# A change to a kernel

A Trainium2 kernel in Tile for eight cores. Each change is traced through the code before it is run; then its result is given, and at the end why.

## The inputs

From the reference program:

~~~python
D_MODEL = 1024
BATCH = 1
SEQ = 256
DEPTH = 2
GRID_W = 64
CTX_LEN = 256
EPS = 1e-6
N_MOD = 6
SSD_EXPAND = 2
D_INNER = SSD_EXPAND * D_MODEL
SSD_HEAD_DIM = 64
SSD_HEADS = D_INNER // SSD_HEAD_DIM
SSD_GROUPS = 8
D_STATE = 128
CONV_K = 5
CHUNK = 128
GN = SSD_GROUPS * D_STATE
CONV_CH = D_INNER + 2 * GN
SSD_IN = D_INNER + CONV_CH + 2 * SSD_HEADS
Q_HEADS = 16
KV_HEADS = 4
Q_PER_KV = Q_HEADS // KV_HEADS
HEAD_DIM = 64
Q_W = Q_HEADS * HEAD_DIM
KV_W = KV_HEADS * HEAD_DIM
WINDOW = 128
BLOCK = 128
ROPE_BASE = 10000.0
AXIS_DIM = HEAD_DIM // 2
ROPE_FREQS = AXIS_DIM // 2
D_FF = 2816
N_EXPERTS = 8
TOP_K = 2
D_FF_EXPERT = 3584
N_SSD = (DEPTH + 1) // 2
N_ATTN = DEPTH // 2
N_DENSE = (DEPTH + 1) // 2
N_MOE = DEPTH // 2
kernel_name = 'hybrid_ssd_swa_moe_dit_block'
F32 = jnp.float32
~~~

The reference program's inputs, by name, type and shape, before any split over the cores:

~~~text
x: bfloat16 [1, 256, 1024]
c: bfloat16 [1, 1024]
ctx: bfloat16 [1, 256, 1024]
c_ctx: bfloat16 [1024]
w_mod: bfloat16 [2, 1024, 6144]
b_mod: bfloat16 [2, 6144]
norm1_w: bfloat16 [2, 1024]
norm2_w: bfloat16 [2, 1024]
ssd_w_in: bfloat16 [1, 1024, 6208]
ssd_conv_w: bfloat16 [1, 5, 4096]
ssd_conv_b: bfloat16 [1, 4096]
ssd_dt_bias: bfloat16 [1, 2, 32]
ssd_a_log: bfloat16 [1, 2, 32]
ssd_d: bfloat16 [1, 2, 32]
ssd_norm_w: bfloat16 [1, 2048]
ssd_w_out: bfloat16 [1, 2048, 1024]
attn_w_qkv: bfloat16 [1, 1024, 1536]
attn_b_qkv: bfloat16 [1, 1536]
attn_sink: bfloat16 [1, 16]
attn_w_o: bfloat16 [1, 1024, 1024]
attn_b_o: bfloat16 [1, 1024]
ffn_w1: bfloat16 [1, 1024, 2816]
ffn_w3: bfloat16 [1, 1024, 2816]
ffn_w2: bfloat16 [1, 2816, 1024]
moe_router: bfloat16 [1, 1024, 8]
moe_w1: bfloat16 [1, 8, 1024, 3584]
moe_w3: bfloat16 [1, 8, 1024, 3584]
moe_w2: bfloat16 [1, 8, 3584, 1024]
final_norm_w: bfloat16 [1024]
~~~

## The kernel

This version passes the check below. Parts that the changes do not touch are left out, as marked.

~~~python
import numpy as np
from concourse import mybir
import concourse.bass as bass
BF = mybir.dt.bfloat16
F16 = mybir.dt.float16
F32 = mybir.dt.float32
I32 = mybir.dt.int32
ACT = mybir.ActivationFunctionType
ALU = mybir.AluOpType
AX = mybir.AxisListType
PSUM = bass.MemoryType.PSUM
ALL = ("core_a", "core_b", "hbm")
G8 = [list(range(8))]
EPS = 1e-6
def input_shard_spec():
    return {
        "w_mod": (None, None, ALL),
        "b_mod": (None, ALL),
        "norm2_w": (None, ALL),
        "ssd_dt_bias": (None, None, ALL),
        "ssd_a_log": (None, None, ALL),
        "ssd_d": (None, None, ALL),
# ... lines 23 to 49 left out
def kernel(tc, ins, outs):
    nc = tc.nc
    V, S, P, T, Y = nc.vector, nc.scalar, nc.gpsimd, nc.tensor, nc.sync
    pid = nc.partition_id()
    pools = []
    def pool(**kw):
        cm = tc.tile_pool(**kw)
        p = cm.__enter__()
        pools.append(cm)
        return p
    def unpool():
        pools.pop().__exit__(None, None, None)
    cst = pool(name="cst", bufs=1)
# ... lines 63 to 65 left out
    def slot(i, dt=BF, name="slot"):
        return big.tile([128, 4096], dt, name=f"{name}{i}", tag=f"s{i}")
    def pa(shape, dt=F32, name="pa"):
        return ps.tile(shape, dt, name=name, tag="a")
    def pe_(shape, dt=F32, name="pe"):
        return ps.tile(shape, dt, name=name, tag="e", bufs=2)
    def pc(shape, dt=F32, name="pc"):
        return ps.tile(shape, dt, name=name, tag="c", bufs=2)
    def after(inst, dep):
        if dep is not None:
            tc.add_manual_dep(
                inst.ins, dep.ins.name,
                mybir.DependencyInfo(mybir.DependencyClass.Sync, mybir.DependencyReason.DATA),
                reason="pace")
    def warm(src, n, dep=None):
        p = pe_([128, 256])
        for _ in range(n):
            after(T.matmul(p[:], lhsT=idh[:], rhs=src, start=True, stop=True), dep)
    def exchange(*ops):
        with tc.collective(replica_groups=G8, shared_outs=[o[1] for o in ops], sems=len(ops)) as cc:
            incs = []
            for sem, (kind, out, in_) in zip(cc.sems, ops):
                kw = dict(repeat="R p f -> S p R f") if kind == "ag" else dict(rearrange="R p S f -> S p R f")
                incs.append(cc.remote_dma_broadcast_einops(out, in_, remote_sem=sem, **kw))
            for sem, inc, (kind, out, in_) in zip(cc.sems, incs, ops):
                cc.wait_inc(sem, inc, acquire=[out])
    onesf = cst.tile([128, 128], F32, name="onesf")
    P.memset(onesf[:], 1.0)
    idf = cst.tile([128, 128], F32, name="idf")
    P.affine_select(out=idf[:], in_=onesf[:], compare_op=ALU.is_equal, fill=0.0, base=0,
                    pattern=[[-1, 128]], channel_multiplier=1)
    rowsA = cst.tile([64, 128], BF, name="rowsA")
    rowsB = cst.tile([64, 128], BF, name="rowsB")
# ... lines 99 to 108 left out
    S.dma_start(out=rowsA[37:39, :], in_=ins["norm2_w"][:, :])
    S.dma_start(out=rowsA[39:40, :], in_=ins["final_norm_w"][:].unsqueeze(0))
    S.dma_start(out=rowsA[36:37, :], in_=n1v[bass.ds(pid, 1), :])
    S.dma_start(out=rowsB[4:6, :], in_=cb[bass.ds(pid * 2, 2), :])
    S.dma_start(out=rowsB[6:8, :].unsqueeze(1), in_=cb[16:32, :].rearrange("(a r) f -> a r f", a=2)[:, bass.ds(pid, 1), :])
    for t in range(2):
        S.dma_start(out=rowsB[8 + 5 * t:13 + 5 * t, :].unsqueeze(1), in_=cw[:, bass.ds(pid * 2 + t, 1), :])
        S.dma_start(out=rowsB[18 + 5 * t:23 + 5 * t, :].unsqueeze(1), in_=cw[:, bass.ds(pid + 16 + 8 * t, 1), :])
    dtb = cst.tile([128, 8], BF, name="dtb")
    alog = cst.tile([128, 8], BF, name="alog")
# ... lines 119 to 122 left out
    Dd = cst.tile([128, 2, 2], BF, name="Dd")
# ... lines 124 to 130 left out
    def load_wm(w, l):
        v = ins["w_mod"][l].rearrange("(h k p) n -> h p k n", h=2, p=128)
        return [Y.dma_start(out=w[h][:, 0:3072].rearrange("p (k n) -> p k n", k=4), in_=v[h]) for h in range(2)]
# ... lines 134 to 144 left out
    idb = cst.tile([128, 128], BF, name="idb")
    V.tensor_copy(idb[:], idf[:])
    idh = cst.tile([128, 128], F16, name="idh")
    V.tensor_copy(idh[:], idf[:])
    epsc = cst.tile([128, 1], F32, name="epsc")
    V.memset(epsc[:], EPS)
    onesb = cst.tile([128, 128], BF, name="onesb")
    V.memset(onesb[:], 1.0)
    triU = cst.tile([128, 128], F32, name="triU")
    P.affine_select(out=triU[:], in_=onesf[:], compare_op=ALU.is_ge, fill=0.0, base=0,
                    pattern=[[1, 128]], channel_multiplier=-1)
    triL = cst.tile([128, 128], F32, name="triL")
    P.affine_select(out=triL[:], in_=onesf[:], compare_op=ALU.is_ge, fill=0.0, base=0,
                    pattern=[[-1, 128]], channel_multiplier=1)
    maskU = cst.tile([128, 128], BF, name="maskU")
    V.tensor_scalar(maskU[:], triU[:], -1.0, 1e30, op0=ALU.add, op1=ALU.mult)
    maskL = cst.tile([128, 128], BF, name="maskL")
    V.tensor_scalar(maskL[:], triL[:], -1.0, 1e30, op0=ALU.add, op1=ALU.mult)
    km = cst.tile([48, 8], F32, name="km")
# ... lines 164 to 167 left out
    rt = cst.tile([128, 390], BF, name="rt")
# ... lines 169 to 172 left out
    o48 = cst.tile([128, 48], BF, name="o48")
# ... lines 174 to 177 left out
    O48 = cst.tile([128, 128], BF, name="O48")
    P.memset(O48[:], 0.0)
    V.tensor_copy(O48[0:48, :], op48[:])
    bdm = cst.tile([6, 2, 128], F32, name="bdm")
    bd6 = cst.tile([6, 2], F32, name="bd6")
# ... lines 183 to 185 left out
    on6 = cst.tile([6, 128], F32, name="on6")
    on1 = cst.tile([6, 1], F32, name="on1")
# ... lines 188 to 190 left out
    for s in range(2):
        t = cst.tile([128, 6], F32, name=f"st6_{s}")
# ... lines 193 to 196 left out
    cA = cst.tile([128, 40], F32, name="cA")
    V.tensor_copy(cA[:], rpa[:, 0:40])
    ex = cst.tile([128, 16], F32, name="ex")
# ... lines 200 to 202 left out
    sc = cst.tile([128, 16], F32, name="sc")
    V.tensor_tensor(sc[:], cA[:, 0:16], ex[:], op=ALU.mult)
    chl = cst.tile([128, 8, 4], F16, name="chl")
# ... lines 206 to 208 left out
    MA = [cst.tile([128, 8, 12], F32, name=f"MA{l}") for l in range(2)]
    mod = cst.tile([128, 2, 6, 2], F32, name="mod")
    def MAv(l):
        return MA[l][:].rearrange("p r (b t) -> p (r b) t", t=2).rearrange("p (m s) t -> p m s t", m=6)
    def mods(l, w):
        mp = pc([128, 6, 4])
        for b in range(6):
            for k in range(8):
                T.matmul(mp[:, b, :], lhsT=w[k // 4][:, k % 4 * 768 + b * 128:k % 4 * 768 + b * 128 + 128], rhs=chl[:, k, :],
                         start=(k == 0), stop=(k == 7))
        tmp = nt.tile([128, 6, 2], F32, name="mtmp")
        V.tensor_tensor(tmp[:], mp[:, :, 2:4], cA[:, 16 + 6 * l:22 + 6 * l].unsqueeze(2).broadcast_to([128, 6, 2]), op=ALU.add)
        send = nt.tile([128, 6, 2], F32, name="msend")
        sd_ = V.tensor_tensor(send[:], mp[:, :, 0:2], tmp[:], op=ALU.add)
        exchange(("ag", MA[l][:], send[:].rearrange("p b t -> p (b t)")))
        V.tensor_copy(mod[:, l].unsqueeze(2), MAv(l)[:, :, bass.ds(pid, 1), :])
        return sd_
    sgs, marks = [], []
    for q in range(2):
        t = cst.tile([128, 256], F16, name=f"sgs{q}")
        P.memset(t[:], 0.0)
        sgs.append(t)
    def zeros(shape, dt, name):
        t = cst.tile(shape, dt, name=name)
        P.memset(t[:], 0.0)
        return t
    def shift6(l, m, name):
        t = cst.tile([128, 8, 6], F16, name=name)
        V.memset(t[:, :, 0:2], 0.0)
        V.tensor_copy(t[:, :, 2:6].rearrange("p k (t d) -> p k t d", t=2), MAv(l)[:, m].unsqueeze(3).broadcast_to([128, 8, 2, 2]))
        return t
    def wshift(sh, wk, n, out, add=None):
        p = pa([128, n])
        for k in range(8):
            T.matmul(p[0:6, :], lhsT=sh[:, k, :], rhs=wk(k), start=(k == 0), stop=(k == 7))
        if add is None:
            V.tensor_copy(out[0:6], p[0:6, :])
        else:
            V.tensor_tensor(out[0:6], p[0:6, :], add, op=ALU.add)
    ssq = cst.tile([128, 4], F32, name="ssq")
    for c in range(4):
        jk = nt.tile([128, 1024], BF, name="jk", bufs=1)
# ... lines 251 to 253 left out
    def stat_post(sums, s, n=2, need_shift=True):
        ln = nt.tile([128, 2], F32, name="ln")
        S.activation(ln[:], sums, ACT.Ln, bias=epsc[:], scale=1.0 / 1024)
        S.activation(st6[s][:, 0:2], ln[:], ACT.Exp, scale=-0.5)
        S.activation(st6[s][:, 2 + 2 * s:4 + 2 * s], ln[:], ACT.Exp, scale=0.5)
        tp = pc([128, 128])
        T.transpose(tp[0:6, :], st6[s][:], idf[:])
        bd = nt.tile([6, 256], F32, name="bd")
        marks.append(V.tensor_tensor(bd[:].rearrange("p (c t) -> p c t", c=2), tp[0:6, :].unsqueeze(1).broadcast_to([6, 2, 128]), bdm[:], op=ALU.mult))
        sg = sgs[s]
        V.tensor_copy(sg[0:6, :], bd[:])
        rp = pa([128, 256])
        T.matmul(rp[:], lhsT=on6[:], rhs=bd[:], start=True, stop=True)
        rb = nt.tile([128, 256], F32, name="rb")
        V.tensor_copy(rb[:], rp[:])
        return rb, sg
    mile_m = mods(0, wm0)
    after(Y.dma_start(out=wdv, in_=win[:, :, 6144:6208]), mile_m)
    after(Y.dma_start(out=wiv[:, :, 256:384], in_=win[:, :, bass.ds(pid * 128 + 4096, 128)]), mile_m)
    after(Y.dma_start(out=wiv[:, :, 384:512], in_=win[:, :, bass.ds(pid * 128 + 5120, 128)]), mile_m)
    after(Y.dma_start(out=wiv[:, :, 0:256], in_=win[:, :, bass.ds(pid * 256 + 2048, 256)]), mile_m)
    after(Y.dma_start(out=wzv, in_=win[:, :, bass.ds(pid * 256, 256)]), mile_m)
    gm1 = cst.tile([128, 8, 2], F32, name="gm1")
    mile_a = V.scalar_tensor_tensor(gm1[:], MAv(0)[:, 1], 1.0, cA[:, 28:36].unsqueeze(2).broadcast_to([128, 8, 2]),
                                    op0=ALU.add, op1=ALU.mult)
    sh1 = shift6(0, 0, "sh1")
    gxA = slot(5, F16, "gxA")
    gx = gxA[:].rearrange("p (k n) -> p k n", k=8)
    for k2 in range(4):
# ... lines 283 to 286 left out
        for j in range(2):
            for s in range(2):
# ... lines 289 to 291 left out
                if j == 0:
                    S.mul(o, i, gm1[:, k, s:s + 1])
                else:
                    V.tensor_scalar(o, i, gm1[:, k, s:s + 1], None, op0=ALU.mult)
    for d in range(2):
        V.tensor_copy(wd8[:, :, 4 * d:4 * d + 4], wdv[:, :, bass.ds(pid * 4 + 32 * d, 4)])
    ws1 = zeros([128, 776], F16, "ws1")
    wshift(sh1, lambda k: wd8[:, k, :], 8, ws1[:, 768:776])
    wshift(sh1, lambda k: wiv[:, k, :], 512, ws1[:, 0:512])
    wshift(sh1, lambda k: wzv[:, k, :], 256, ws1[:, 512:768])
    post1 = [stat_post(ssq[:, 2 * s:2 * s + 2], s) for s in range(2)]
    rs1 = cst.tile([128, 4], F32, name="rs1")
    for s in range(2):
        V.tensor_copy(rs1[:, 2 * s:2 * s + 2], st6[s][:, 0:2])
    def paced(**kw):
        after(Y.dma_start(**kw), mile_a)
    for i in load_wm(wm1, 1):
        after(i, mile_a)
    woT = slot(8, name="wo")
    wo = woT[:, 0:2048].rearrange("p (k f) -> p k f", k=16)
    paced(out=wo, in_=ins["ssd_w_out"][0].rearrange("(k p) f -> p k f", p=128))
    fw1T, fw3T, fw2T = slot(9, name="fw1"), slot(10, name="fw3"), slot(11, name="fw2")
    w1 = fw1T[:, 0:2816].rearrange("p (k f) -> p k f", k=8)
    w3 = fw3T[:, 0:2816].rearrange("p (k f) -> p k f", k=8)
    w2 = fw2T[:, 0:3072].rearrange("p (k f) -> p k f", k=3)
    paced(out=w1, in_=ins["ffn_w1"][0].rearrange("(k p) f -> p k f", p=128))
    paced(out=w3, in_=ins["ffn_w3"][0].rearrange("(k p) f -> p k f", p=128))
    paced(out=w2[:, 0:2, :], in_=ins["ffn_w2"][0, 0:256, :].rearrange("(k p) f -> p k f", p=128))
    paced(out=w2[0:96, 2, :], in_=ins["ffn_w2"][0, 256:352, :])
    qkvT = slot(12, name="qkv")
    wq = qkvT[:, 0:1024].rearrange("p (k f) -> p k f", k=8)
    wk = qkvT[:, 1024:2048].rearrange("p (k f) -> p k f", k=8)
# ... lines 324 to 330 left out
    paced(out=wao, in_=ins["attn_w_o"][0].rearrange("(k p) f -> p k f", p=128))
    tab = nc.inline_tensor(rope_tables(), name="rope_tab")
    rope = cst.tile([128, 512], F32, name="rope")
    paced(out=rope[:], in_=tab[:])
    sink = cst.tile([128, 2], BF, name="sink")
    paced(out=sink[:], in_=ins["attn_sink"][0].partition_broadcast(128))
# ... lines 337 to 341 left out
    rw = cst.tile([128, 8], BF, name="rw")
# ... lines 343 to 347 left out
    def load(i, t, dep=None):
        if i < 14:
            g = i // 2 * 512
            d = Y.dma_start(out=t[:].rearrange("p (k f) -> p k f", k=8), in_=(m1v if i % 2 == 0 else m3v)[:, :, g:g + 512])
        else:
            g = (i - 14) * 4
            d = Y.dma_start(out=t[:].rearrange("p (k f) -> p k f", k=4), in_=m2v[:, g:g + 4, :])
        after(d, dep)
    def prefetch(slots, dep=None):
        for sl in slots:
            t = slot(sl, name="moe")
            load(len(pieces), t, dep)
            pieces.append(t)
    prefetch([0, 1, 2], mile_a)
    xr = cst.tile([128, 512], F32, name="xr")
    xown = cst.tile([128, 4, 128], BF, name="xown")
    after(V.tensor_copy(xown[:], xtv[:, :, bass.ds(pid * 128, 128)]), mile_a)
    xp = pa([128, 4, 128], BF)
    for c in range(4):
        T.transpose(xp[:, c, :], xown[:, c, :], idb[:])
    V.tensor_copy(xr[:], xp[:].rearrange("p c f -> p (c f)"))
    rpb = pa([128, 64], BF)
    T.transpose(rpb[:], rowsB[:], idb[0:64, 0:64])
    cB = cst.tile([128, 32], F32, name="cB")
    V.tensor_copy(cB[:], rpb[:, 0:32])
    sd = pool(name="sd", bufs=1)
    dtp = pc([128, 4, 8])
    for c in range(4):
        for k in range(8):
            T.matmul(dtp[:, c, :], lhsT=gx[:, k, c * 128:c * 128 + 128], rhs=wd8[:, k, :], start=(k == 0), stop=False)
        T.matmul(dtp[:, c, :], lhsT=post1[c // 2][1][:, c % 2 * 128:c % 2 * 128 + 128], rhs=ws1[:, 768:776], start=False, stop=True)
    dv = sd.tile([128, 4, 8], F32, name="dv")
    for c in range(4):
        V.scalar_tensor_tensor(dv[:, c, :], dtp[:, c, :], rs1[:, c:c + 1], dtb[:], op0=ALU.mult, op1=ALU.add)
    Ab = sd.tile([128, 8], F32, name="Ab")
    S.activation(Ab[:], alog[:], ACT.Exp)
    V.tensor_scalar(Ab[:], Ab[:], -1.0, None, op0=ALU.mult)
    da = sd.tile([128, 4, 8], F32, name="da")
    S.activation(da[:], dv[:], ACT.Abs)
    S.activation(da[:], da[:], ACT.Exp, scale=-1.0)
    S.activation(da[:], da[:], ACT.Ln, bias=1.0)
    dt = sd.tile([128, 4, 8], F32, name="dt")
    V.scalar_tensor_tensor(dt[:], dv[:], 0.0, da[:], op0=ALU.max, op1=ALU.add)
    at = sd.tile([128, 4, 8], F32, name="at")
    V.tensor_tensor(at[:], dt[:], Ab[:].unsqueeze(1).broadcast_to([128, 4, 8]), op=ALU.mult)
    ldt = sd.tile([128, 4, 8], F32, name="ldt")
    V.tensor_scalar(ldt[:], dt[:], 1e-30, None, op0=ALU.max)
    S.activation(ldt[:], ldt[:], ACT.Ln)
    cp = pc([128, 2, 4, 8])
    T.matmul(cp[:, 1], lhsT=onesf[:], rhs=at[:], start=True, stop=True)
    T.matmul(cp[:, 0, :, 0:4], lhsT=triU[:], rhs=at[:, :, 0:4], start=True, stop=True)
    T.matmul(cp[:, 0, :, 4:8], lhsT=triL[:], rhs=at[:, :, 4:8], start=True, stop=True)
    tot = sd.tile([128, 4, 8], F32, name="tot")
    V.tensor_copy(tot[:], cp[:, 1])
    cum = sd.tile([128, 2, 4, 8], F32, name="cum")
# ... lines 403 to 409 left out
    r1 = sd.tile([128, 2, 32], F32, name="r1")
# ... lines 411 to 419 left out
    Rall = sd.tile([48, 512], BF, name="Rall")
    V.tensor_copy(Rall[:], rrp[:, 1].rearrange("p c f -> p (c f)"))
    Lt = sd.tile([128, 512], BF, name="Lt")
    P.memset(Lt[:], 0.0)
    S.copy(Lt[0:48, :], rrp[:, 0].rearrange("p c f -> p (c f)"))
    Rm = [sd.tile([128, 8, 256], BF, name=f"Rm{s}", tag=f"Rm{s}") for s in range(2)]
    for s in range(2):
# ... lines 427 to 430 left out
    tc8 = sd.tile([128, 8], F32, name="tc8")
    V.tensor_tensor(tc8[:], tot[:, 0, :], tot[:, 1, :], op=ALU.add)
    tl = sd.tile([128, 2, 8], F32, name="tl")
    V.tensor_tensor(tl[:], tc8[:].unsqueeze(1).broadcast_to([128, 2, 8]), cum[:, 0, 0:2, :], op=ALU.subtract)
    chain_end = S.activation(tl[:], tl[:], ACT.Exp)
    diag = sd.tile([128, 24, 128], BF, name="diag")
    Ddf = sd.tile([128, 4], F32, name="Ddf")
    after(V.tensor_copy(Ddf[:], Dd[:].rearrange("p d t -> p (d t)")), mile_a)
    for t in (10, 11, 12, 13, 14, 15, 16, 17, 18, 19, 0, 1, 2, 3, 4, 5, 6, 7, 8, 9, 20, 21, 22, 23):
        after(V.tensor_scalar(diag[:, t, :], idb[:], cB[:, 8 + t:9 + t] if t < 20 else Ddf[:, t - 20:t - 19], None, op0=ALU.mult),
              mile_a)
    cvs, xss = [], []
    for s in range(2):
        cv = sd.tile([128, 4, 260], F16, name=f"cv{s}")
        V.memset(cv[:, :, 0:2], 0.0)
        V.memset(cv[:, :, 258:260], 0.0)
        cvs.append(cv)
        xss.append(sd.tile([128, 4, 256], F16, name=f"xs{s}"))
    def proj(wv_, c0, wsc, s):
        p = pa([128, 2, 256])
        for j in range(2):
            for k in range(8):
                T.matmul(p[:, j, :], lhsT=wv_[:, k, c0 + j * 128:c0 + j * 128 + 128], rhs=gx[:, k, s * 256:s * 256 + 256],
                         start=(k == 0), stop=False)
            T.matmul(p[:, j, :], lhsT=ws1[:, wsc + j * 128:wsc + j * 128 + 128], rhs=post1[s][1][:], start=False, stop=True)
        return p
    def rbc(rb, n):
        return rb[:].unsqueeze(1).broadcast_to([128, n, 256])
    E = {}
    last_exp = None
    def decay(s, tab):
        for d in range(2):
            for jc in range(2):
                full = (jc == d)
                n = 256 if full else 128
                i0 = 0 if full else 128 * (1 - d)
                dj = jc * 128 - i0
                c = 2 * s + jc
                w = 2 if full else 4
                e = sd.tile([128, 4, n], F16, name=f"E{s}{d}{jc}")
                for h in range(0, 4, w):
                    hd = d * 4 + h
                    sp = pe_([128, w, n])
                    T.matmul(sp[:], lhsT=Lt[:, c * 128:c * 128 + 128], rhs=Rm[s][:, hd:hd + w, i0:i0 + n], start=True, stop=False)
                    T.matmul(sp[:, :, dj:dj + 128], lhsT=idb[:],
                             rhs=(maskU if d == 0 else maskL)[:].unsqueeze(1).broadcast_to([128, w, 128]), start=False, stop=True)
                    after(S.activation(e[:, h:h + w, :], sp[:], ACT.Exp), tab)
                E[s, d, jc] = e
    ea = sd.tile([128, 8, 256], F16, name="ea")
    zss = [sd.tile([128, 2, 256], F32, name=f"zs{s}") for s in range(2)]
    def inputs(s, dep):
        cv, xs = cvs[s], xss[s]
        for t in (2, 0):
            p = proj(wiv, t * 128, t * 128, s)
            V.tensor_tensor(cv[:, t:t + 2, 2:258], p[:], rbc(post1[s][0], 2), op=ALU.mult)
        zp = sd.tile([128, 2, 256], F32, name="zp")
        p = proj(wzv, 0, 512, s)
        V.tensor_tensor(zp[:], p[:], rbc(post1[s][0], 2), op=ALU.mult)
        for t2 in (2, 0):
            p = pa([128, 2, 256])
            for t in (t2, t2 + 1):
                for k in range(5):
                    T.matmul(p[:, t - t2, :], lhsT=diag[:, t * 5 + k, :], rhs=cv[:, t, k:k + 256], start=(k == 0), stop=(k == 4))
            for t in (t2, t2 + 1):
                after(S.activation(xs[:, t, :], p[:, t - t2, :], ACT.Silu, bias=cB[:, 4 + t:5 + t]), dep)
        a = S.activation(zss[s][:], zp[:], ACT.Silu)
        after(a, dep)
        return a
    def table_after(a):
        i = S.preload_act_table_set("natural_log_exp_and_others")
        after(i, a)
        return i
    stt = sd.tile([128, 2, 256], F16, name="stt")
    cs = sd.tile([128, 8, 256], F16, name="cs", tag="Rm0")
    gA = [slot(13, F16, "gA"), slot(14, F16, "gB")]
    def segment_in(s):
        xs, zs = xss[s], zss[s]
        for jc in range(2):
            p = pa([128, 256])
            T.matmul(p[:], lhsT=xs[:, 2, jc * 128:jc * 128 + 128], rhs=xs[:, 3, :], start=True, stop=True)
            cbt = sd.tile([128, 256], F16, name=f"cb{jc}")
            V.tensor_copy(cbt[:], p[:])
            e, o = E[s, jc, jc], E[s, 1 - jc, jc]
            ed = e[:, :, jc * 128:jc * 128 + 128]
            V.tensor_tensor(ed, ed, o[:], op=ALU.add)
            V.tensor_tensor(e[:], e[:], cbt[:].unsqueeze(1).broadcast_to([128, 4, 256]), op=ALU.mult)
        xk = sd.tile([128, 2, 256], F16, name="xk")
        p = pa([128, 2, 2, 128], F16)
        for c in range(2):
            for t in range(2):
                T.transpose(p[:, c, t, :], xs[:, t, c * 128:c * 128 + 128], idh[:])
        V.tensor_copy(xk[:], p[:].rearrange("p c t f -> p c (t f)"))
        if s == 0:
            bk = sd.tile([128, 2, 128], F16, name="bk")
            p = pa([128, 2, 128], F16)
            for c in range(2):
                T.transpose(p[:, c, :], xs[:, 2, c * 128:c * 128 + 128], idh[:])
            V.tensor_copy(bk[:], p[:])
            xt = sd.tile([128, 2, 2, 4, 64], F16, name="xt")
            for c in range(2):
                for d in range(2):
                    P.tensor_tensor(xt[:, c, d], xk[:, c, :].rearrange("p (h e) -> p h e", h=4),
                                    tl[:, c, d * 4:d * 4 + 4].unsqueeze(2).broadcast_to([128, 4, 64]), op=ALU.mult)
            stp = pa([128, 2, 256])
            for d in range(2):
                for c in range(2):
                    T.matmul(stp[:, d, :], lhsT=bk[:, c, :], rhs=xt[:, c, d].rearrange("p h e -> p (h e)"),
                             start=(c == 0), stop=(c == 1))
            V.tensor_copy(stt[:], stp[:])
        else:
            V.tensor_tensor(cs[:], ea[:], xs[:, 3, :].unsqueeze(1).broadcast_to([128, 8, 256]), op=ALU.mult)
        return xk
    def segment_out(s, tab, xk):
        xs, zs = xss[s], zss[s]
        g = sd.tile([128, 2, 256], F32, name="g")
        gsq = sd.tile([128, 2, 256], BF, name="gsq")
        yp = pa([128, 2, 256])
        for t in range(2):
            for q in range(2):
                h = 2 * t + q
                o = yp[q * 64:q * 64 + 64, t, :]
                for jc in range(2):
                    T.matmul(o, lhsT=xk[:, jc, h * 64:h * 64 + 64], rhs=E[s, jc, jc][:, h, :], start=(jc == 0), stop=False)
                if s == 1:
                    for d in range(2):
                        T.matmul(o, lhsT=stt[:, d, h * 64:h * 64 + 64], rhs=cs[:, d * 4 + h, :], start=False, stop=False)
            for d in range(2):
                T.matmul(yp[:, t, :], lhsT=diag[:, 20 + 2 * d + t, :], rhs=xs[:, t, :], start=False, stop=(d == 1))
        V.tensor_tensor(g[:], yp[:], zs[:], op=ALU.mult)
        S.activation(gsq[:], g[:], ACT.Square)
        p = pa([128, 256])
        for t in range(2):
            T.matmul(p[:], lhsT=onesb[:], rhs=gsq[:, t, :], start=(t == 0), stop=(t == 1))
        gr = sd.tile([128, 256], F32, name="gr")
        a = S.activation(gr[:], p[:], ACT.Ln, bias=epsc[:], scale=1.0 / 256)
        after(a, tab)
        last = S.activation(gr[:], gr[:], ACT.Exp, scale=-0.5)
        gn = sd.tile([128, 2, 256], F16, name=f"gn{s}")
        for t in range(2):
            V.scalar_tensor_tensor(gn[:, t, :], g[:, t, :], cB[:, t:t + 1], gr[:], op0=ALU.mult, op1=ALU.mult)
        exchange(("ag", gA[s][:].rearrange("p (r n) -> p r n", r=8), gn[:].rearrange("p t n -> p (t n)")))
        return last
    def residual(src, l, m, s):
        a = s * 256
        return V.scalar_tensor_tensor(xr[:, a:a + 256], src, mod[:, l, m, s:s + 1], xr[:, a:a + 256], op0=ALU.mult, op1=ALU.add)
    def gather_norm(out, j, s):
        a = s * 256
        gs = nt.tile([128, 256], F16, name="gs")
        V.tensor_scalar(gs[:], xr[:, a:a + 256], gm[:, j, s:s + 1], None, op0=ALU.mult)
        sq = nt.tile([128, 256], BF, name="sq")
        S.activation(sq[:], xr[:, a:a + 256], ACT.Square)
        sp = pc([128, 2])
        for c in range(2):
            T.matmul(sp[:, c:c + 1], lhsT=sq[:, c * 128:c * 128 + 128], rhs=onesb[:, 0:1], start=True, stop=True)
        ss = nt.tile([128, 2], F32, name="ss")
        V.tensor_copy(ss[:], sp[:])
        sa = nt.tile([128, 8, 2], F32, name="sa")
        exchange(("ag", out, gs[:]), ("ag", sa[:], ss[:]))
        return sa
    def norm_post(sa, s):
        su = nt.tile([128, 2], F32, name="su")
        V.tensor_reduce(su[:], sa[:].rearrange("p r c -> p c r"), axis=AX.X, op=ALU.add)
        return stat_post(su[:], s)
    hB, sas, mile = [], [], []
    def halves(t, s):
        return t[:].rearrange("p (s r n) -> p s r n", s=2, r=8)[:, s]
    def out_proj(s):
        p = pa([128, 256])
        gv = gA[s][:].rearrange("p (r t n) -> p r t n", r=8, t=2)
        for k in range(16):
            T.matmul(p[:], lhsT=wo[:, k, :], rhs=gv[:, k // 2, k % 2, :], start=(k == 0), stop=(k == 15))
        r = residual(p[:], 0, 2, s)
        if s == 0:
            hB.append(slot(5, F16, "hB"))
        sas.append(gather_norm(halves(hB[0], s), 0, s))
        return r
    tab0 = table_after(inputs(0, chain_end))
    decay(0, tab0)
    mods(1, wm1)
    sh2 = shift6(0, 3, "sh2")
    sh3 = shift6(1, 0, "sh3")
    gm = cst.tile([128, 3, 2], F32, name="gm")
    for j, (l, m, col) in enumerate(((0, 4, 37), (1, 1, 36), (1, 4, 38))):
        V.tensor_scalar(gm[:, j, :], mod[:, l, m, :], 1.0, cA[:, col:col + 1], op0=ALU.add, op1=ALU.mult)
    prefetch([6])
    last0 = segment_out(0, tab0, segment_in(0))
    decay(1, tab0)
    for d in range(2):
        for h in range(0, 4, 2):
            sp = pe_([128, 2, 256])
            T.matmul(sp[:], lhsT=O48[:], rhs=Rm[1][:, d * 4 + h:d * 4 + h + 2, :], start=True, stop=True)
            after(S.activation(ea[:, d * 4 + h:d * 4 + h + 2, :], sp[:], ACT.Exp), tab0)
    ws2 = zeros([128, 704], F16, "ws2")
    wshift(sh2, lambda k: w1[:, k, :], 352, ws2[:, 0:352])
    wshift(sh2, lambda k: w3[:, k, :], 352, ws2[:, 352:704])
    last_proj = inputs(1, last0)
    ws3 = zeros([128, 320], F16, "ws3")
    wshift(sh3, lambda k: wq[:, k, :], 128, ws3[:, 0:128], brow[0:6, 0:128])
    wshift(sh3, lambda k: wk[:, k, :], 128, ws3[:, 128:256], brow[0:6, 128:256])
    wshift(sh3, lambda k: wv[:, k, :], 64, ws3[:, 256:320], brow[0:6, 256:320])
    xk1 = segment_in(1)
    out_proj(0)
    prefetch([7], last_proj)
    segment_out(1, table_after(last_proj), xk1)
    unpool()
    ff = pool(name="ff", bufs=1)
    def ffn_up(s, mid=None):
        rb, sg = norm_post(sas[s], s)
        ag = ff.tile([128, 3, 256], F16, name=f"ag{s}")
        for m in range(3):
            r = 128 if m < 2 else 96
            p = pa([128, 2, 256])
            for j, w in ((0, w1), (1, w3)):
                for k in range(8):
                    T.matmul(p[0:r, j, :], lhsT=w[:, k, m * 128:m * 128 + r], rhs=halves(hB[0], s)[:, k, :], start=(k == 0), stop=False)
                T.matmul(p[0:r, j, :], lhsT=ws2[:, j * 352 + m * 128:j * 352 + m * 128 + r], rhs=sg[:], start=False, stop=True)
            u = ff.tile([128, 2, 256], F32, name="u", bufs=2)
            V.tensor_tensor(u[0:r], p[0:r], rb[0:r, :].unsqueeze(1).broadcast_to([r, 2, 256]), op=ALU.mult)
            e = ff.tile([128, 256], F32, name="e", bufs=2)
            V.tensor_scalar(e[0:r, :], u[0:r, 0, :], -80.0, None, op0=ALU.max)
            S.activation(e[0:r, :], e[0:r, :], ACT.Exp, scale=-1.0)
            S.activation(e[0:r, :], e[0:r, :], ACT.Ln, bias=1.0)
            S.activation(e[0:r, :], e[0:r, :], ACT.Exp, scale=-1.0)
            ab = ff.tile([128, 256], F32, name="ab", bufs=2)
            V.tensor_tensor(ab[0:r, :], u[0:r, 0, :], u[0:r, 1, :], op=ALU.mult)
            V.tensor_tensor(ag[0:r, m, :], ab[0:r, :], e[0:r, :], op=ALU.mult)
            if m == 0 and mid is not None:
                mid()
        return ag
    def ffn_down(s, ag):
        fs = ff.tile([128, 8, 256], F16, name=f"fs{s}")
        for q in range(4):
            p = pa([128, 2, 256])
            for j in range(2):
                s8 = 2 * q + j
                for m in range(3):
                    r = 128 if m < 2 else 96
                    T.matmul(p[:, j, :], lhsT=w2[0:r, m, s8 * 128:s8 * 128 + 128], rhs=ag[0:r, m, :], start=(m == 0), stop=(m == 2))
            if q % 2:
                V.tensor_copy(fs[:, 2 * q:2 * q + 2, :], p[:])
            else:
                S.copy(fs[:, 2 * q:2 * q + 2, :], p[:])
        fr = ff.tile([128, 8, 256], F16, name=f"fr{s}")
        exchange(("a2a", fr[:], fs[:]))
        return fr
    def ffn_sum(s, fr):
        p = pa([128, 256])
        for r in range(8):
            T.matmul(p[:], lhsT=idh[:], rhs=fr[:, r, :], start=(r == 0), stop=(r == 7))
        residual(p[:], 0, 5, s)
        return gather_norm(halves(hC, s), 1, s)
    hC = slot(4, F16, "hC")
    ag0 = ffn_up(0)
    prefetch([3], marks[-1])
    out_proj(1)
    fr0 = ffn_down(0, ag0)
    sa3 = []
    ag1 = ffn_up(1, lambda: sa3.append(ffn_sum(0, fr0)))
    prefetch([8, 13, 14], marks[-1])
    fr1 = ffn_down(1, ag1)
    an = pool(name="an", bufs=1)
    kk = an.tile([128, 512], F32, name="kk")
    qq = an.tile([128, 256], F32, name="qq")
    vt = an.tile([128, 4, 64], F16, name="vt")
    perm = [(i + 16) % 32 for i in range(32)]
    nsink = an.tile([128, 2], F32, name="nsink")
    V.tensor_scalar(nsink[:], sink[:], -1.0, None, op0=ALU.mult)
    sink4 = an.tile([128, 2, 2], F32, name="sink4")
    V.tensor_copy(sink4[:], sink[:].unsqueeze(2).broadcast_to([128, 2, 2]))
    def kv_proj(s, sg):
        kp = pa([128, 256])
        for k in range(8):
            T.matmul(kp[:], lhsT=wk[:, k, :], rhs=halves(hC, s)[:, k, :], start=(k == 0), stop=False)
        T.matmul(kp[:], lhsT=ws3[:, 128:256], rhs=sg[:], start=False, stop=True)
        return kp
    def v_proj(s, sg):
        vp = pa([128, 2, 64])
        for c in range(2):
            for k in range(8):
                T.matmul(vp[:, c, :], lhsT=halves(hC, s)[:, k, c * 128:c * 128 + 128], rhs=wv[:, k, :], start=(k == 0), stop=False)
            T.matmul(vp[:, c, :], lhsT=sg[:, c * 128:c * 128 + 128], rhs=ws3[:, 256:320], start=False, stop=True)
        for c in range(2):
            S.mul(vt[:, 2 * s + c, :], vp[:, c, :], st6[s][:, c:c + 1])
    rb, sg = norm_post(sa3[0], 0)
    prefetch([5], marks[-1])
    kp = kv_proj(0, sg)
    V.tensor_tensor(kk[:, 0:256], kp[:], rb[:], op=ALU.mult)
    v_proj(0, sg)
    sa3.append(ffn_sum(1, fr1))
    rb, sg = norm_post(sa3[1], 1)
    prefetch([9, 10, 11], marks[-1])
    rop = an.tile([128, 2, 256], F32, name="rop")
    V.tensor_tensor(rop[:], rope[:].rearrange("p (a n) -> p a n", a=2), rbc(rb, 2), op=ALU.mult)
    kp = kv_proj(1, sg)
    qp = pa([128, 256])
    for k in range(8):
        T.matmul(qp[:], lhsT=wq[:, k, :], rhs=halves(hC, 1)[:, k, :], start=(k == 0), stop=False)
    T.matmul(qp[:], lhsT=ws3[:, 0:128], rhs=sg[:], start=False, stop=True)
    for (dst, src, nm) in ((kk[:, 256:512], kp, "k"), (qq[:], qp, "q")):
        sh = an.tile([128, 256], F32, name="sh" + nm)
        V.stream_shuffle(sh[:], src[:], perm)
        t2 = an.tile([128, 256], F32, name="t2" + nm)
        V.tensor_tensor(t2[:], src[:], rop[:, 0, :], op=ALU.mult)
        V.tensor_tensor(sh[:], sh[:], rop[:, 1, :], op=ALU.mult)
        mile_q = V.tensor_tensor(dst, t2[:], sh[:], op=ALU.add)
    v_proj(1, sg)
    prefetch([4], mile_q)
    units = [(q, b) for b in range(2) for q in range(2)]
    mx = an.tile([128, 4], F32, name="mx")
    nm = an.tile([128, 4], F32, name="nm")
    den = an.tile([128, 4], F32, name="den")
    pt = an.tile([128, 4, 4, 128], F16, name="pt")
    sps = []
    for q, b in units:
        sp = pa([128, 512])
        T.matmul(sp[:], lhsT=qq[q * 64:q * 64 + 64, b * 128:b * 128 + 128], rhs=kk[q * 64:q * 64 + 64, :],
                 start=True, stop=False)
        mo = 384 if b == 0 else 256
        T.matmul(sp[:, mo:mo + 128], lhsT=idb[:], rhs=(maskL if b == 0 else maskU)[:], start=False, stop=True)
        sps.append(sp)
    op = [pc([128, 128]) for _ in range(2)]
    for u, (q, b) in enumerate(units):
        V.reduce_max(mx[:, u:u + 1], sps[u][:], axis=AX.X)
        V.tensor_scalar(nm[:, u:u + 1], mx[:, u:u + 1], -0.125, nsink[:, q:q + 1], op0=ALU.mult, op1=ALU.min)
        pn = an.tile([128, 512], F16, name="pn", bufs=2)
        S.activation(pn[:], sps[u][:], ACT.Exp, bias=nm[:, u:u + 1], scale=0.125, accum_out=den[:, u:u + 1])
        tp = pe_([128, 4, 128], F16)
        for c in range(4):
# ... lines 759 to 762 left out
    es = an.tile([128, 2, 2], F32, name="es")
    V.tensor_tensor(es[:], nm[:].rearrange("p (b q) -> p b q", b=2), sink4[:].rearrange("p q b -> p b q"), op=ALU.add)
    S.activation(es[:], es[:], ACT.Exp)
    V.tensor_tensor(den[:], den[:], es[:].rearrange("p b q -> p (b q)"), op=ALU.add)
    V.reciprocal(den[:], den[:])
    ot = an.tile([128, 256], F16, name="ot")
    otp = pe_([128, 2, 128], F16)
    for b in range(2):
        on = an.tile([128, 128], F16, name="on", bufs=2)
        for q in range(2):
            V.tensor_scalar(on[:, q * 64:q * 64 + 64], op[b][:, q * 64:q * 64 + 64], den[:, 2 * b + q:2 * b + q + 1], None, op0=ALU.mult)
        T.transpose(otp[:, b, :], on[:], idh[:])
    V.tensor_copy(ot[:], otp[:].rearrange("p b n -> p (b n)"))
    oA = ff.tile([128, 8, 256], F16, name="oA", tag="fs0")
    warm(ot[:], 10)
    exchange(("ag", oA[:], ot[:]))
    p = pa([128, 256])
    for k in range(8):
        T.matmul(p[:], lhsT=wao[:, k, :], rhs=oA[:, k, :], start=(k == 0), stop=(k == 7))
    yo = an.tile([128, 256], F32, name="yo")
    V.tensor_scalar(yo[:], p[:], cB[:, 2:3], None, op0=ALU.add)
    mile_x3 = residual(yo[:], 1, 2, 1)
    unpool()
    unpool()
    mo = pool(name="mo", bufs=1)
    rwf = mo.tile([128, 8], F32, name="rwf")
    V.tensor_copy(rwf[:], rw[:])
    shb = mo.tile([128, 128], F32, name="shb")
    V.tensor_copy(shb[:], mod[:, 1, 3, 1:2].broadcast_to([128, 128]))
    iot = mo.tile([128, 256], F32, name="iot")
    P.iota(iot[:], pattern=[[1, 256]], base=1, channel_multiplier=0, allow_small_or_imprecise_dtypes=True)
    CASES = (64, 80, 96, 112, 128, 256)
    g4 = mo.tile([128, 256], F32, name="g4")
    V.tensor_scalar(g4[:], xr[:, 256:512], gm[:, 2, 1:2], None, op0=ALU.mult)
    sq4 = mo.tile([128, 256], BF, name="sq4")
# ... lines 798 to 804 left out
    lg1 = mo.tile([128, 26], F32, name="lg1")
# ... lines 806 to 809 left out
    ht = mo.tile([128, 256], F16, name="ht")
    S.copy(ht[:], tp[:].rearrange("p c f -> p (c f)"))
    lgA = mo.tile([128, 8, 26], F32, name="lgA")
    hD = mo.tile([128, 8, 256], F16, name="hD", tag="hD")
    warm(ht[:], 10)
    exchange(("ag", lgA[:], lg1[:]), ("ag", hD[:], ht[:]))
    lgs = mo.tile([128, 26], F32, name="lgs")
    V.tensor_reduce(lgs[:], lgA[:].rearrange("p r c -> p c r"), axis=AX.X, op=ALU.add)
    rs4 = mo.tile([128, 2], F32, name="rs4")
    S.activation(rs4[:], lgs[:, 24:26], ACT.Ln, bias=epsc[:], scale=1.0 / 1024)
    S.activation(rs4[:], rs4[:], ACT.Exp, scale=-0.5)
    lg = mo.tile([128, 2, 8], F32, name="lg")
    msk = mo.tile([128, 2, 8], F32, name="msk")
    cmb = mo.tile([128, 2, 8], F32, name="cmb")
    for c in range(2):
        V.scalar_tensor_tensor(lg[:, c, :], lgs[:, c * 8:c * 8 + 8], rs4[:, c:c + 1], lgs[:, 16:24], op0=ALU.mult, op1=ALU.add)
        m8 = mo.tile([128, 8], F32, name="m8", bufs=2)
        V.max(m8[:], lg[:, c, :])
        V.tensor_scalar(msk[:, c, :], lg[:, c, :], m8[:, 1:2], None, op0=ALU.is_ge)
        n1 = mo.tile([128, 1], F32, name="n1", bufs=2)
        V.tensor_scalar(n1[:], m8[:, 0:1], -1.0, None, op0=ALU.mult)
        S.activation(cmb[:, c, :], lg[:, c, :], ACT.Exp, bias=n1[:])
        dn = mo.tile([128, 1], F32, name="dn", bufs=2)
        V.tensor_tensor(cmb[:, c, :], cmb[:, c, :], msk[:, c, :], op=ALU.mult)
# ... lines 834 to 836 left out
    me = mo.tile([128, 2], F32, name="me")
    ge = mo.tile([128, 2], F32, name="ge")
    V.tensor_copy(me[:].unsqueeze(2), msk[:, :, bass.ds(pid, 1)])
    V.tensor_copy(ge[:].unsqueeze(2), cmb[:, :, bass.ds(pid, 1)])
    pn = pc([1, 1])
    T.matmul(pn[:], lhsT=onesf[:, 0:1], rhs=me[:, 0:1], start=True, stop=False)
    T.matmul(pn[:], lhsT=onesf[:, 0:1], rhs=me[:, 1:2], start=False, stop=True)
    casef = mo.tile([1, 1], F32, name="casef")
    V.tensor_scalar(casef[:], pn[:], 1.0 / 16, 15.0 / 32 - 4, op0=ALU.mult, op1=ALU.add)
    cse = mo.tile([1, 1], I32, name="cse")
    cse_i = V.tensor_scalar(cse[:], casef[:], 0.0, float(len(CASES) - 1), op0=ALU.max, op1=ALU.min)
    pp = pa([128, 2])
    T.matmul(pp[:, 0:1], lhsT=triU[:], rhs=me[:, 0:1], start=True, stop=True)
    T.matmul(pp[:, 1:2], lhsT=triU[:], rhs=me[:, 1:2], start=True, stop=False)
    T.matmul(pp[:, 1:2], lhsT=onesf[:], rhs=me[:, 0:1], start=False, stop=True)
    pos = mo.tile([128, 2], F32, name="pos")
    after(V.tensor_copy(pos[:], pp[:]), cse_i)
    warm(ht[:], 6, cse_i)
    mr = mo.tile([128, 2], F32, name="mr")
    mile_r = V.tensor_tensor(mr[:], me[:], rs4[:], op=ALU.mult)
    prefetch([12], mile_r)
    for i in range(2):
        t = mo.tile([128, 4096], BF, name=f"mox{i}")
        load(len(pieces), t, mile_r)
        pieces.append(t)
    NS = len(pieces)
    es_ = mo.tile([128, 8, 256], F16, name="esend")
    sh4 = MAv(1)[:, 3, :, 1]
    sl = mo.tile([128, 2, 128], F16, name="sl")
    sg = mo.tile([128, 2, 128], F16, name="sg")
    hg = mo.tile([128, 8, 128], F16, name="hg")
    sgt = mo.tile([128, 256], F16, name="sgt")
    aT = mo.tile([128, 28, 128], F16, name="aT")
    a0 = mo.tile([128, 512], F16, name="a0")
    yf = mo.tile([128, 8, 128], F16, name="yf")
    yt = mo.tile([128, 1024], F16, name="yt")
    def dispatch(b):
# ... lines 874 to 876 left out
        for k4 in range(2):
# ... lines 878 to 882 left out
            V.tensor_tensor(hg[:, k4 * 4:k4 * 4 + 4, :], p[:],
                            sh4[:, k4 * 4:k4 * 4 + 4].unsqueeze(2).broadcast_to([128, 4, 128]), op=ALU.add)
        for c in range(2):
            V.tensor_scalar(sg[:, c, :], iot[:, b * 128:b * 128 + 128], pos[:, c:c + 1], ge[:, c:c + 1],
                            op0=ALU.is_equal, op1=ALU.mult)
        p = pa([128, 2, 128], F16)
        for c in range(2):
            T.transpose(p[:, c, :], sg[:, c, :], idh[:])
        V.tensor_copy(sgt[:], p[:].rearrange("p c f -> p (c f)"))
    def first_group():
        ps_ = [pa([128, 512]) for _ in range(2)]
        for p, w in zip(ps_, pieces):
            for k in range(8):
                T.matmul(p[:], lhsT=hg[:, k, :], rhs=w[:, k * 512:k * 512 + 512], start=(k == 0), stop=(k == 7))
        return ps_
    def expert(n, b, first=None):
        def piece(i):
            t = pieces[i % NS]
            if i >= NS:
                load(i, t)
            return t
        if b > 0:
            for i in range(NS):
                load(i, pieces[i])
        if first is not None:
            sv = mo.tile([128, 4, 128], F32, name="sv_b", bufs=2)
            S.activation(sv[:].rearrange("p m n -> p (m n)"), first[0][:], ACT.Silu)
            V.tensor_tensor(a0[:], sv[:].rearrange("p m n -> p (m n)"), first[1][:], op=ALU.mult)
        for m4 in range(0 if first is None else 1, 7):
# ... lines 912 to 918 left out
            sv = mo.tile([128, 4, 128], F32, name="sv_b", bufs=2)
            S.activation(sv[:, :, 0:n], p1[:], ACT.Silu)
            V.tensor_tensor(aT[:, m4 * 4:m4 * 4 + 4, 0:n], sv[:, :, 0:n], p3[:], op=ALU.mult)
            if first is not None and m4 == 1:
                p = pa([128, 4, 128], F16)
                for m in range(4):
# ... lines 925 to 927 left out
        py = [None, None]
        def down(hf, f):
            if f == 0:
                py[hf] = pa([128, 4, n])
            for m in range(28):
                o = m % 4 * 1024 + hf * 512 + f * 128
                T.matmul(py[hf][:, f, :], lhsT=wd[m // 4][:, o:o + 128], rhs=aT[:, m, 0:n], start=(m == 0), stop=(m == 27))
        def evac(hf):
            y = yf[:, hf * 4:hf * 4 + 4, 0:n]
            V.tensor_copy(y[:, 0:2], py[hf][:, 0:2])
            S.copy(y[:, 2:4], py[hf][:, 2:4])
        def turn(hf):
            p = pa([128, 4, 128], F16)
            for f in range(4):
                T.transpose(p[0:n, f, :], yf[:, hf * 4 + f, 0:n], idh[:])
            y = yt[0:n, hf * 512:hf * 512 + 512].rearrange("p (f e) -> p f e", f=4)
            V.tensor_copy(y[:, 0:2], p[0:n, 0:2])
            S.copy(y[:, 2:4], p[0:n, 2:4])
        def scatter(s):
            p = pa([128, 2, 256])
            for j in range(2):
                T.matmul(p[:, j, :], lhsT=yt[0:n, (s + j) * 128:(s + j) * 128 + 128], rhs=sgt[0:n, :], start=True, stop=True)
            if b > 0:
                V.tensor_tensor(es_[:, s:s + 2, :], es_[:, s:s + 2, :], p[:], op=ALU.add)
            elif s % 4 == 0:
                V.tensor_copy(es_[:, s:s + 2, :], p[:])
            else:
                S.copy(es_[:, s:s + 2, :], p[:])
# ... lines 956 to 969 left out
    ET = mybir.EngineType
# ... lines 971 to 981 left out
    er = mo.tile([128, 8, 256], F16, name="erecv")
# ... lines 983 to 988 left out
    dfw = mo.tile([128, 128], F32, name="dfw")
    V.tensor_scalar(dfw[:], idf[:], cA[:, 39:40], None, op0=ALU.mult)
    sq5 = mo.tile([128, 256], BF, name="sq5")
# ... lines 992 to 995 left out
    ss5 = mo.tile([128, 2], F32, name="ss5")
# ... lines 997 to 1000 left out
    xf = mo.tile([128, 256], F16, name="xf")
    V.tensor_copy(xf[:], tp[:].rearrange("p c f -> p (c f)"))
    fA = mo.tile([128, 8, 256], F16, name="fA", tag="hD")
    sa5 = mo.tile([128, 8, 2], F32, name="sa5")
    exchange(("ag", sa5[:], ss5[:]), ("ag", fA[:], xf[:]))
    su5 = mo.tile([128, 2], F32, name="su5")
    V.tensor_reduce(su5[:], sa5[:].rearrange("p r c -> p c r"), axis=AX.X, op=ALU.add)
    rs5 = mo.tile([128, 2], F32, name="rs5")
    S.activation(rs5[:], su5[:], ACT.Ln, bias=epsc[:], scale=1.0 / 1024)
    S.activation(rs5[:], rs5[:], ACT.Exp, scale=-0.5)
    for c in range(2):
        ob = mo.tile([128, 1024], BF, name=f"ob{c}")
# ... lines 1013 to 1024 left out
~~~

## The check

Each version is built for the chip and then run in the instruction-level simulator with its race detector on. The run must end, and the outputs must be finite and agree with the reference within bounds. A version can fail by a data race, a semaphore race, a deadlock, NaN or inf, wrong values, a read of memory that it has not written, or a refusal by the build. The simulator fills memory that was never written with NaN and refuses most reads of bytes that still belong to an earlier tile. Tile gives a tile its slot at its first write; tiles of one tag take their slots in the order in which the code first writes them, while other ready work may be reordered; a deadlock over slots is found when the kernel is built.

## Change 1, to the kernel above

~~~diff
--- before.py
+++ after.py
@@ -370,6 +370,7 @@
     T.transpose(rpb[:], rowsB[:], idb[0:64, 0:64])
     cB = cst.tile([128, 32], F32, name="cB")
     V.tensor_copy(cB[:], rpb[:, 0:32])
+    up = pool(name="up", bufs=1)
     sd = pool(name="sd", bufs=1)
     dtp = pc([128, 4, 8])
     for c in range(4):
@@ -540,7 +541,7 @@
         else:
             V.tensor_tensor(cs[:], ea[:], xs[:, 3, :].unsqueeze(1).broadcast_to([128, 8, 256]), op=ALU.mult)
         return xk
-    def segment_out(s, tab, xk):
+    def segment_out(s, tab, xk, mid=None):
         xs, zs = xss[s], zss[s]
         g = sd.tile([128, 2, 256], F32, name="g")
         gsq = sd.tile([128, 2, 256], BF, name="gsq")
@@ -559,6 +560,8 @@
         V.tensor_tensor(g[:], yp[:], zs[:], op=ALU.mult)
         S.activation(gsq[:], g[:], ACT.Square)
         p = pa([128, 256])
+        if mid is not None:
+            mid()
         for t in range(2):
             T.matmul(p[:], lhsT=onesb[:], rhs=gsq[:, t, :], start=(t == 0), stop=(t == 1))
         gr = sd.tile([128, 256], F32, name="gr")
@@ -604,6 +607,29 @@
             hB.append(slot(5, F16, "hB"))
         sas.append(gather_norm(halves(hB[0], s), 0, s))
         return r
+    def ffn_up(s, post, mid=None):
+        rb, sg = post
+        ag = up.tile([128, 3, 256], F16, name=f"ag{s}")
+        for m in range(3):
+            r = 128 if m < 2 else 96
+            p = pa([128, 2, 256])
+            for j, w in ((0, w1), (1, w3)):
+                for k in range(8):
+                    T.matmul(p[0:r, j, :], lhsT=w[:, k, m * 128:m * 128 + r], rhs=halves(hB[0], s)[:, k, :], start=(k == 0), stop=False)
+                T.matmul(p[0:r, j, :], lhsT=ws2[:, j * 352 + m * 128:j * 352 + m * 128 + r], rhs=sg[:], start=False, stop=True)
+            u = up.tile([128, 2, 256], F32, name="u", bufs=2)
+            V.tensor_tensor(u[0:r], p[0:r], rb[0:r, :].unsqueeze(1).broadcast_to([r, 2, 256]), op=ALU.mult)
+            e = up.tile([128, 256], F32, name="e", bufs=2)
+            V.tensor_scalar(e[0:r, :], u[0:r, 0, :], -80.0, None, op0=ALU.max)
+            S.activation(e[0:r, :], e[0:r, :], ACT.Exp, scale=-1.0)
+            S.activation(e[0:r, :], e[0:r, :], ACT.Ln, bias=1.0)
+            S.activation(e[0:r, :], e[0:r, :], ACT.Exp, scale=-1.0)
+            ab = up.tile([128, 256], F32, name="ab", bufs=2)
+            V.tensor_tensor(ab[0:r, :], u[0:r, 0, :], u[0:r, 1, :], op=ALU.mult)
+            V.tensor_tensor(ag[0:r, m, :], ab[0:r, :], e[0:r, :], op=ALU.mult)
+            if m == 0 and mid is not None:
+                mid()
+        return ag
     tab0 = table_after(inputs(0, chain_end))
     decay(0, tab0)
     mods(1, wm1)
@@ -631,32 +657,12 @@
     xk1 = segment_in(1)
     out_proj(0)
     prefetch([7], last_proj)
-    segment_out(1, table_after(last_proj), xk1)
+    fpost = []
+    segment_out(1, table_after(last_proj), xk1, lambda: fpost.append(norm_post(sas[0], 0)))
+    ag0 = ffn_up(0, fpost[0], lambda: out_proj(1))
+    prefetch([3], marks[-1])
     unpool()
     ff = pool(name="ff", bufs=1)
-    def ffn_up(s, mid=None):
-        rb, sg = norm_post(sas[s], s)
-        ag = ff.tile([128, 3, 256], F16, name=f"ag{s}")
-        for m in range(3):
-            r = 128 if m < 2 else 96
-            p = pa([128, 2, 256])
-            for j, w in ((0, w1), (1, w3)):
-                for k in range(8):
-                    T.matmul(p[0:r, j, :], lhsT=w[:, k, m * 128:m * 128 + r], rhs=halves(hB[0], s)[:, k, :], start=(k == 0), stop=False)
-                T.matmul(p[0:r, j, :], lhsT=ws2[:, j * 352 + m * 128:j * 352 + m * 128 + r], rhs=sg[:], start=False, stop=True)
-            u = ff.tile([128, 2, 256], F32, name="u", bufs=2)
-            V.tensor_tensor(u[0:r], p[0:r], rb[0:r, :].unsqueeze(1).broadcast_to([r, 2, 256]), op=ALU.mult)
-            e = ff.tile([128, 256], F32, name="e", bufs=2)
-            V.tensor_scalar(e[0:r, :], u[0:r, 0, :], -80.0, None, op0=ALU.max)
-            S.activation(e[0:r, :], e[0:r, :], ACT.Exp, scale=-1.0)
-            S.activation(e[0:r, :], e[0:r, :], ACT.Ln, bias=1.0)
-            S.activation(e[0:r, :], e[0:r, :], ACT.Exp, scale=-1.0)
-            ab = ff.tile([128, 256], F32, name="ab", bufs=2)
-            V.tensor_tensor(ab[0:r, :], u[0:r, 0, :], u[0:r, 1, :], op=ALU.mult)
-            V.tensor_tensor(ag[0:r, m, :], ab[0:r, :], e[0:r, :], op=ALU.mult)
-            if m == 0 and mid is not None:
-                mid()
-        return ag
     def ffn_down(s, ag):
         fs = ff.tile([128, 8, 256], F16, name=f"fs{s}")
         for q in range(4):
@@ -680,12 +686,9 @@
         residual(p[:], 0, 5, s)
         return gather_norm(halves(hC, s), 1, s)
     hC = slot(4, F16, "hC")
-    ag0 = ffn_up(0)
-    prefetch([3], marks[-1])
-    out_proj(1)
     fr0 = ffn_down(0, ag0)
     sa3 = []
-    ag1 = ffn_up(1, lambda: sa3.append(ffn_sum(0, fr0)))
+    ag1 = ffn_up(1, norm_post(sas[1], 1), lambda: sa3.append(ffn_sum(0, fr0)))
     prefetch([8, 13, 14], marks[-1])
     fr1 = ffn_down(1, ag1)
     an = pool(name="an", bufs=1)
@@ -782,6 +785,7 @@
     yo = an.tile([128, 256], F32, name="yo")
     V.tensor_scalar(yo[:], p[:], cB[:, 2:3], None, op0=ALU.add)
     mile_x3 = residual(yo[:], 1, 2, 1)
+    unpool()
     unpool()
     unpool()
     mo = pool(name="mo", bufs=1)
~~~

### Trace

1. Hunks in order.
 - `up = pool(name="up", bufs=1)` opens a new SBUF pool just before `sd`.
 - `segment_out` gains `mid`, called after `p = pa([128, 256])` and before the first matmul into `p` (PSUM tag "a").
 - `ffn_up` moves up and takes `post`; its tiles `ag0`, `ag1`, `u`, `e`, `ab` come from `up` instead of `ff`.
 - The call site: `norm_post(sas[0], 0)` runs inside `segment_out(1)`, `ffn_up(0)` runs before `sd` closes, with `out_proj(1)` as its `mid`, then `prefetch([3], marks[-1])`.
 - The later calls to `ffn_up(0)`, `prefetch([3])` and `out_proj(1)` go; `ffn_up(1)` gets `norm_post(sas[1], 1)`.
 - A third `unpool()` is added before `mo`.

2. Pool stack. Before the change it was ..., `sd`; then ..., `ff`, `an`; then ..., `mo`. After it: ..., `up`, `sd`; the first `unpool()` pops `sd`; `ff` and `an` go above `up`; three `unpool()` calls pop `an`, `ff`, `up`. `ag1` is last read by `ffn_down(1, ag1)`, before those pops. The order is balanced, and `oA` with `tag="fs0"` still finds `fs0` in `ff`.

3. PSUM order in `segment_out(1)`. Does `p`, requested before `mid()`, hold a slot of tag "a" while `rp` in `stat_post` asks for one? A slot is taken at the first write. `rp` is first written by the `T.matmul(rp[:], lhsT=on6[:], ...)` inside `mid`, and is freed by `V.tensor_copy(rb[:], rp[:])`; `p` is first written afterwards. `yp` was read earlier by the `V.tensor_tensor(g[:], yp[:], ...)`. No cycle arises. `tp` uses tag "c" and is freed by the multiply into `bd` and nothing later.

4. Shared state of `stat_post`. Does the earlier `norm_post(sas[0], 0)` overwrite `sgs[0]` or `st6[0]` while segment work still needs the old value? `proj(..., 0)` reads `post1[0][1]`, which is `sgs[0]`, only in `inputs(0)`. `inputs(1)` reads `sgs[1]`. `rs1` copied `st6[0][:, 0:2]` at the start, and `dtp` read `sgs[0]` before that point. Tile orders the overwrite after those reads. `norm_post(sas[1], 1)` still comes after `inputs(1)`.

5. `rb` in `nt`. `post1` holds two `rb` tiles at once: `stat_post` makes both before `inputs(0)` reads the first. With no `bufs` argument on `rb`, `nt` must have at least two slots per tag, or the passing code could not build. The third `rb`, from `mid`, needs `post1[0][0]` released, whose last reader is in `inputs(0)`; the fourth needs `post1[1][0]` released, last read in `inputs(1)`. Both precede in code.

6. `out_proj(1)` within `ffn_up(0)` after m = 0. It reads `gA[1]`, filled by the exchange that ends `segment_out(1)`. It writes `halves(hB[0], 1)`, columns 2048 to 4095, while m = 1 and 2 read columns 0 to 2047. The bytes are disjoint, and if tracking were coarser it would only add waits. `hB` was appended by `out_proj(0)`. `fpost[0]` exists because `mid` runs before `segment_out` returns. `ws2` was written before `inputs(1)`. `marks[-1]` at `prefetch([3])` is still the s = 0 mark, and the piece order 0,1,2,6,7,3 is unchanged.

7. Space is the remaining question, since `up` now coexists with `sd`; formerly these tiles sat in `ff`, after `sd` closed. Size of `up` per partition: `ag0` and `ag1` 3·256·2 = 1536 each, 3072; `u` 2·2048 = 4096; `e` 2·1024 = 2048; `ab` 2048. The sum is 11264 bytes.

8. `big`: tags s0 to s14 are all used in the printed lines (0, 1, 2, 3, 4, 5, 6, 7, 8, 9, 10, 11, 12, 13, 14), 15·8192 = 122880 at one slot each.

9. `sd`, printed tiles: the seven small ones from `dv` to `tot` 800, `cum` 256, `r1` 256, `Rall` and `Lt` 2048, `Rm` 8192, `tc8`, `tl`, `Ddf` about 128, `diag` 6144, `cv` 4160, `xs` 4096, `E` (four of 2048 and four of 1024) 12288, `ea` 4096, `zs` 4096, `zp` 2048, `stt` 1024, `cb` 1024, `xk` 1024, `bk` 512, `xt` 2048, `g` 2048, `gsq` and `gr` 2048, `gn` 2048. `cs` shares `Rm0`. The sum is about 60380.

10. `cst`, printed tiles: `onesf`, `idf`, `triU`, `triL`, `on6` 2560; `rowsA`, `rowsB`, `idb`, `idh`, `onesb`, `maskU`, `maskL`, `O48` 2048; `rt` 780; `bdm` 1024; `MA` 768; `sgs` 1024; `ws1`, `ws2`, `ws3` 3600; `rope` and `xr` 4096; `xown` 1024; then the small ones (`cA`, `cB`, `sh1` to `sh3`, `mod`, `o48`, `ex`, `sc`, `chl`, `gm1` and others) about 1400. The sum is about 18300, without left-out tiles such as the one behind `brow`.

11. `nt` at two slots: `jk` 2048 once; `bd` 1024, `rb` 1024, `gs` 512, `sq` 512, and some 300 of small tiles, doubled, 6700. The sum is about 8700.

12. Total before: 122880 + 60380 + 18300 + 8700 = 210260, plus left-out tiles. The Trainium skill's SBUF page gives 224 KiB active, about 208 KiB usable after the descriptor scratch, which is 212992. The passing version fits with at most 2732 left. After: 210260 + 11264 = 221524, over by 8532 before any left-out tile is counted. No slot is shrunk and no `sd` tile removed to pay for it.

13. Could the limit be the full 229376? Then the new total would fit. The `mo` phase gives a cross-check: its printed tiles, with `mox0` and `mox1` at 8192 each, come to about 59 to 60 KiB in decimal thousands, so that phase also fills just under 212992. A kernel that adds weight buffers until space ends fits the 208 KiB limit, though this does not prove it.

14. Weighing. Dependencies, PSUM slots and pool order close: steps 2 to 6. The space sum does not: `up` and `sd` live together need about 221.5 thousand bytes against about 208 KiB. Allocation is settled while the kernel is built, before any instruction runs, so the forecast is a refusal for lack of SBUF space; the residual doubt is the size of the scratch reserve.

Verdict before the run: the build refuses it (chance of passing: 24 in 100).

### Result

The version was refused by the build.

~~~text
ValueError: Not enough space for pool "sd" with 58.96875 kb per partition, max_allocated=0 in MemoryType.SB. There was 49.65625 kb per partition left
Pool allocated at kernel.py:65
~~~

## Trying a fix

Step 12 found the overrun. The message gives "sd" 58.96875 kb with 49.65625 left. `up` takes 11, so 60.65625 remained before it, a surplus of 1.6875. Only `ag0`, 1.5 kb, must outlive `sd`; scratch can reuse the `Rm` slots, and `ag1` can live in `ff`.

~~~diff
--- before.py
+++ after.py
@@ -608,7 +608,7 @@
         sas.append(gather_norm(halves(hB[0], s), 0, s))
         return r
-    def ffn_up(s, post, mid=None):
+    def ffn_up(s, post, pl, mid=None):
         rb, sg = post
-        ag = up.tile([128, 3, 256], F16, name=f"ag{s}")
+        ag = (up if s == 0 else pl).tile([128, 3, 256], F16, name=f"ag{s}")
         for m in range(3):
             r = 128 if m < 2 else 96
@@ -618,12 +618,13 @@
                     T.matmul(p[0:r, j, :], lhsT=w[:, k, m * 128:m * 128 + r], rhs=halves(hB[0], s)[:, k, :], start=(k == 0), stop=False)
                 T.matmul(p[0:r, j, :], lhsT=ws2[:, j * 352 + m * 128:j * 352 + m * 128 + r], rhs=sg[:], start=False, stop=True)
-            u = up.tile([128, 2, 256], F32, name="u", bufs=2)
+            ut = pl.tile([128, 1024], F32, name="ut", tag=f"Rm{1 - m % 2}")
+            u = ut[:, 0:512].rearrange("p (j n) -> p j n", j=2)
             V.tensor_tensor(u[0:r], p[0:r], rb[0:r, :].unsqueeze(1).broadcast_to([r, 2, 256]), op=ALU.mult)
-            e = up.tile([128, 256], F32, name="e", bufs=2)
+            e = ut[:, 512:768]
             V.tensor_scalar(e[0:r, :], u[0:r, 0, :], -80.0, None, op0=ALU.max)
             S.activation(e[0:r, :], e[0:r, :], ACT.Exp, scale=-1.0)
             S.activation(e[0:r, :], e[0:r, :], ACT.Ln, bias=1.0)
             S.activation(e[0:r, :], e[0:r, :], ACT.Exp, scale=-1.0)
-            ab = up.tile([128, 256], F32, name="ab", bufs=2)
+            ab = ut[:, 768:1024]
             V.tensor_tensor(ab[0:r, :], u[0:r, 0, :], u[0:r, 1, :], op=ALU.mult)
             V.tensor_tensor(ag[0:r, m, :], ab[0:r, :], e[0:r, :], op=ALU.mult)
@@ -660,5 +661,5 @@
     fpost = []
     segment_out(1, table_after(last_proj), xk1, lambda: fpost.append(norm_post(sas[0], 0)))
-    ag0 = ffn_up(0, fpost[0], lambda: out_proj(1))
+    ag0 = ffn_up(0, fpost[0], sd, lambda: out_proj(1))
     prefetch([3], marks[-1])
     unpool()
@@ -689,5 +690,5 @@
     fr0 = ffn_down(0, ag0)
     sa3 = []
-    ag1 = ffn_up(1, norm_post(sas[1], 1), lambda: sa3.append(ffn_sum(0, fr0)))
+    ag1 = ffn_up(1, norm_post(sas[1], 1), ff, lambda: sa3.append(ffn_sum(0, fr0)))
     prefetch([8, 13, 14], marks[-1])
     fr1 = ffn_down(1, ag1)
~~~

`up` shrinks to 1.5 kb, leaving 59.15625 kb for the unchanged 58.96875 kb of `sd`: 0.1875 kb spare. `Rm[1]` and `cs` have their last reads before `ffn_up(0)` writes their slots, and each scratch tile is exactly 4096 bytes. In the later phase `up` and `ff` together hold the former total. Remaining risks are rounding in the allocator and an ordering or slot fault that the refusal hid. Chance of passing: 83 in 100.

The patched version passed the check.

The run confirms that the smaller `up` fits and that the reused slots pass; the patched version was not run on a chip. The patch cures the fault for the check. It gives up two-slot buffering of `u`, `e` and `ab` one by one: the three now share a slot, with two slots taken in turn over m. The early `ffn_up(0)` and its `mid` calls stay.

## Why change 1 failed

The rule comes from the message: a pool must fit in what the open pools leave. The limit behind it is not printed; about 208 KiB usable is the Trainium skill's SBUF figure. Before the change `ag`, `u`, `e` and `ab` lived in `ff`, opened only after `sd` was closed, so the two never had to fit together.

On a chip. The build refuses this version, so no program exists and nothing reaches a chip.

The trace in hindsight. The forecast was right. Steps 7 to 12 decided it: the 11264 bytes of `up`, and the `sd` sum of about 60380, against 60384 in the message. The overrun of 8532 "before any left-out tile is counted" became 9536, and the room of "at most 2732" was 1728.

Step 5 says more than the printed lines prove with "could not build": the reads of the first `rb` in `inputs(0)` do not need the second `rb`, so one slot could have meant a wait and not a deadlock. The `nt` sum took two slots per tag from the inference of step 5, and the `cst` sum leaves out the tiles on lines that are not printed.

The doubt of step 13 is settled as likely 208 KiB: the printed sums for `big`, `cst` and `nt`, with `up` and the 49.65625 kb left, come to about 207 KiB.

Steps 3 to 6 were not put to a run in the refused version, but the patched version keeps the `mid` call and the early `ffn_up(0)` and passes.

To carry over. When a change moves tiles into a pool that is open together with pools it did not share time with before, add the new bytes to every pool live at that point and compare with the usable SBUF; if there is no room, look for tags in the open pool whose tiles are dead and large enough.
